# A change to a kernel

A Trainium2 kernel in raw Bass. Each change is traced through the code before it is run; then its result is given, and at the end why.

## The inputs

From the reference program:

~~~python
D_MODEL = 1024
BATCH = 1
SEQ = 1024
DEPTH = 1
N_MEM = 256
D_MIX = D_MODEL
D_RNN = D_MIX // 2
RNN_HEADS = 8
RNN_HEAD_DIM = D_RNN // RNN_HEADS
CONV_WIDTH = 4
LRU_C = 8.0
D_POOL = D_MIX // 4
POOL_WINDOWS = (2, 4, 8, 16)
POOL_GROUPS = len(POOL_WINDOWS)
POOL_GROUP_DIM = D_POOL // POOL_GROUPS
MAX_WINDOW = max(POOL_WINDOWS)
D_XATTN = D_MIX // 4
XATTN_HEADS = 4
XATTN_HEAD_DIM = D_XATTN // XATTN_HEADS
D_IN = 2 * D_RNN + D_POOL + D_XATTN
N_EXPERTS = 32
TOP_K = 4
D_FF = D_MODEL
SWIGLU_ALPHA = 1.702
SWIGLU_LIMIT = 7.0
MOE_BLOCK = 128
RMS_EPS = 1e-6
kernel_name = "hymba_rglru_pool_memxattn_moe"
_drawn_inputs = setup_inputs
def setup_inputs(seed: int = 0) -> dict:
    key = jax.random.key(seed)
    ks = jax.random.split(key, 24)
    f32 = jnp.float32
    L = DEPTH
    def nrm(k, shape, scale):
        return jax.random.normal(k, shape, f32) * scale
    a_c = jax.random.uniform(ks[9], (L, D_RNN), f32, 0.9, 0.999)
    a0 = a_c ** (1.0 / LRU_C)
    lru_lambda = jnp.log(a0) - jnp.log1p(-a0)
    return {
        "x": nrm(ks[0], (BATCH, SEQ, D_MODEL), 1.0),
        "mem": nrm(ks[1], (BATCH, N_MEM, D_MODEL), 1.0),
        "norm_mix_g": 1.0 + nrm(ks[2], (L, D_MODEL), 0.02),
        "w_in": nrm(ks[3], (L, D_MODEL, D_IN), D_MODEL ** -0.5),
        "conv_w": nrm(ks[4], (L, CONV_WIDTH, D_RNN), CONV_WIDTH ** -0.5),
        "conv_b": nrm(ks[5], (L, D_RNN), 0.01),
        "w_rg_a": nrm(ks[6], (L, RNN_HEADS, RNN_HEAD_DIM, RNN_HEAD_DIM), RNN_HEAD_DIM ** -0.5),
        "b_rg_a": nrm(ks[7], (L, D_RNN), 0.01),
        "w_rg_i": nrm(ks[8], (L, RNN_HEADS, RNN_HEAD_DIM, RNN_HEAD_DIM), RNN_HEAD_DIM ** -0.5),
        "b_rg_i": nrm(ks[10], (L, D_RNN), 0.01),
        "lru_lambda": lru_lambda,
        "w_pool": nrm(ks[11], (L, POOL_GROUPS, POOL_GROUP_DIM, POOL_GROUP_DIM), POOL_GROUP_DIM ** -0.5),
        "pool_scale": 1.0 + nrm(ks[12], (L, D_POOL), 0.1),
        "mem_norm_g": 1.0 + nrm(ks[13], (L, D_MODEL), 0.02),
        "w_mem_kv": nrm(ks[14], (L, D_MODEL, 2 * D_XATTN), D_MODEL ** -0.5),
        "w_out": nrm(ks[15], (L, D_MIX, D_MODEL), D_MIX ** -0.5),
        "norm_ffn_g": 1.0 + nrm(ks[16], (L, D_MODEL), 0.02),
        "w_router": nrm(ks[17], (L, D_MODEL, N_EXPERTS), D_MODEL ** -0.5),
        "b_router": nrm(ks[18], (L, N_EXPERTS), 0.01),
        "w_gu": nrm(ks[19], (L, N_EXPERTS, D_MODEL, 2 * D_FF), D_MODEL ** -0.5),
        "b_gu": nrm(ks[20], (L, N_EXPERTS, 2 * D_FF), 0.01),
        "w_down": nrm(ks[21], (L, N_EXPERTS, D_FF, D_MODEL), D_FF ** -0.5),
        "b_down": nrm(ks[22], (L, N_EXPERTS, D_MODEL), 0.01),
        "final_norm_g": 1.0 + nrm(ks[23], (D_MODEL,), 0.02),
    }
def setup_inputs(seed=0):
    import zlib
    import numpy as np
    out = dict(_drawn_inputs(seed))
    spreads = {}
    factors = {'b_rg_a': 52.001,
     'b_rg_i': 31.595,
     'mem_norm_g': 4.605,
     'b_gu': 8.0,
     'b_down': 8.0,
     'final_norm_g': 8.448,
     'b_router': 2.97}
    for name, (base, spread) in spreads.items():
        noise = np.random.default_rng([zlib.crc32(name.encode()), seed]).standard_normal(out[name].shape)
        drawn = base * np.exp(spread * noise) if base else spread * noise
        out[name] = __import__('jax').numpy.asarray(drawn.astype(out[name].dtype))
    for name, factor in factors.items():
        out[name] = (out[name] * factor).astype(out[name].dtype)
    return out
~~~

## The kernel

This version passes the check below. Parts that the changes do not touch are left out, as marked.

~~~python
import concourse.bass as bass
import numpy as np
from concourse import mybir
from contextlib import ExitStack
F32 = mybir.dt.float32
F32R = mybir.dt.float32r
I32 = mybir.dt.int32
U32 = mybir.dt.uint32
ALU = mybir.AluOpType
ACT = mybir.ActivationFunctionType
AX = mybir.AxisListType
P = 128
SEQ, D = 1024, 1024
TT, KT = SEQ // P, D // P
HALF = 512
N_MEM = 256
MT = N_MEM // P
D_RNN, D_POOL, D_XATTN = 512, 256, 256
D_IN = 2 * D_RNN + D_POOL + D_XATTN
RT, PT_ = D_RNN // P, D_POOL // P
CONV = 4
POOL_WINDOWS = (2, 4, 8, 16)
PAD = max(POOL_WINDOWS)
HEADS, HD = 4, 64
E, TOPK = 32, 4
FF = D
EPS = 1e-6
LRU_C = 8.0
SWIGLU_ALPHA, SWIGLU_LIMIT = 1.702, 7.0
UNIT = 256
TAIL = P // 2
CAP = SEQ
UNITS_PER_E = CAP // UNIT
DUMP = P
ROWS = SEQ + DUMP
# ... lines 36 to 43 stand in the diff
    eng.wait_ge(sem, value)
    eng.sem_inc(held, 1)
def ring_value(item, slots):
    return 16 * (item // slots + 1)
def mixer_phase(nc, dram, scratch, shared):
    ctx = ExitStack()
    with ctx:
        start = {"raw": shared["raw_start"]}
        def sb(name, shape, dt=F32):
            tensor = ctx.enter_context(nc.sbuf_tensor(name, shape, dt))
            start[name] = nc.sbuf_base - int(np.prod(shape[1:])) * 4
            return tensor
        def split_in(name, shape, of, byte=0):
            return nc.alloc_sbuf_tensor_at(name, shape, F32R, offset=start[of] + byte)
        def sem(name):
            return ctx.enter_context(nc.semaphore(name))
        raw, utab, ps = shared["raw"], shared["utab"], shared["ps"]
        def bank(i, n=1):
# ... lines 62 to 68 stand in the diff
        w_in_split = [split_in(f"w_in_split{i}", [P, 2, KT, P], "mixedT", (RT + 2 * i) * SEQ * 4) for i in range(2)]
        region_c = sb("region_c", [P, 3 * (PAD + SEQ) + 4 * SEQ])
        def c_tile(i):
            if i < 3:
                return region_c[:, i * (PAD + SEQ):(i + 1) * (PAD + SEQ)]
            o = 3 * (PAD + SEQ) + (i - 3) * SEQ
            return region_c[:, o:o + SEQ]
        u_pad, r_pad, i_pad = c_tile(0), c_tile(1), c_tile(2)
        uc, a_t, m_t, g_t = c_tile(3), c_tile(4), c_tile(5), c_tile(6)
        x2 = [c_tile(0)[:, 0:D], c_tile(1)[:, 0:D]]
        h2 = [c_tile(2)[:, 0:D], c_tile(3)]
        h2T = [c_tile(4).rearrange("p (k t) -> p k t", k=KT), c_tile(5).rearrange("p (k t) -> p k t", k=KT)]
        g2_row = c_tile(6)
        region_d = sb("region_d", [P, KT * 2 * D_XATTN + KT * N_MEM])
        w_kv_sb = region_d[:, 0:KT * 2 * D_XATTN].rearrange("p (k n) -> p k n", k=KT)
        memnT = region_d[:, KT * 2 * D_XATTN:].rearrange("p (k m) -> p k m", k=KT)
        prob = region_d[:, 0:2 * D].rearrange("p (b h m) -> p b h m", b=2, h=HEADS)
        probT = region_d[:, 2 * D:4 * D].rearrange("p (b h c t) -> p b h c t", b=2, h=HEADS, c=MT)
        qT = region_d[:, 4 * D:4 * D + 2 * SEQ].rearrange("p (c t) -> p c t", c=2)
        mixed_hi = [split_in(f"mixed_hi{i}", [P, KT, P], "w_in_sb", i * D * 4) for i in range(2)]
        mixed_lo = [split_in("mixed_lo0", [P, KT, P], "w_in_sb", 2 * D * 4), split_in("mixed_lo1", [P, KT, P], "region_d")]
        kT = sb("kT", [P, 2, N_MEM])
        v_sb = sb("v_sb", [P, MT, D_XATTN])
        ident = sb("ident", [P, P])
        lower = sb("lower", [P, P])
        ones = sb("ones", [P, P])
        blockdiag = sb("blockdiag", [P, 10, P])
        vrows = sb("vrows", [64, P])
        vec = sb("vec", [P, V_N])
        small = sb("small", [P, 64])
        lam = sb("lam", [P, 8, RT])
        inv_w = sb("inv_w", [P, PT_, PAD])
        iota_e = sb("iota_e", [P, E])
        iota_p = sb("iota_p", [P, 1])
        tokid = sb("tokid", [P, TT], I32)
        empty = a_t[:, 0:2 * UNIT].bitcast(I32).rearrange("p (s w) -> p s w", w=2)
        w_r_sb = sb("w_r_sb", [P, KT, E])
        b_r_row = sb("b_r_row", [P, E])
        logits = sb("logits", [P, E])
        top8 = sb("top8", [P, 8])
        idx8 = sb("idx8", [P, 8], U32)
        idxf = sb("idxf", [P, TOPK])
        onehot = sb("onehot", [P, TOPK, E])
        picked = sb("picked", [P, TOPK, E])
        mask = sb("mask", [P, E])
        run = sb("run", [P, E])
        slotm = sb("slotm", [P, E])
        slotf = sb("slotf", [P, TOPK])
        sloti = sb("sloti", [P, TT, TOPK], I32)
        entry = sb("entry", [P, TT, TOPK, 2], I32)
        gexp = sb("gexp", [P, TOPK])
        cnt = sb("cnt", [P, 8, E])
        ucol = sb("ucol", [P, 12])
        mx = sb("mx", [P, 4, HEADS])
        ss, ms, sd, rs = (small[:, i * 10:(i + 1) * 10] for i in range(4))
        ss2, ms2, sd2, rs2 = (small[:, 40 + i * 2:42 + i * 2] for i in range(4))
        rows_in = [sem(f"rows_in{i}") for i in range(7)]
        w_in_in = [sem(f"w_in_in{i}") for i in range(3)]
        vrows_in, bd_in, kv_in, wout_in, router_in = (sem(n) for n in ("vrows_in", "bd_in", "kv_in", "wout_in", "router_in"))
        gain_in = sem("gain_in_ffn")
        consts, bd_zero, zero_set, zero_out, table_set = (sem(n) for n in ("consts", "bd_zero", "zero_set", "zero_out", "table_set"))
        vecT_ready, vec_done, lam_abs, lam_exp, lam_done, inv_done = (sem(n) for n in ("vecT_ready", "vec_done", "lam_abs", "lam_exp", "lam_done", "inv_done"))
        ss_done, ms_done, sd_done, xn_done, xT_ready, xT_done = (sem(n) for n in ("ss_done", "ms_done", "sd_done", "xn_done", "xT_ready", "xT_done"))
        proj_ready, kv_ready, kv_done = (sem(n) for n in ("proj_ready", "kv_ready", "kv_done"))
        u_done, pu_done, conv_done, gates_ready, sig_done, tanh_done, neg_done, mult_done, gelu_done, rnn_done = (
            sem(n) for n in ("u_done", "pu_done", "conv_done", "gates_ready", "sig_done", "tanh_done", "neg_done", "mult_done", "gelu_done", "rnn_done"))
        pads_zero, d_done, pool_ready, pool_done, q_done = (sem(n) for n in ("pads_zero", "d_done", "pool_ready", "pool_done", "q_done"))
        s_ready, nmax_done, exp_done, prob_done, pT_ready, pT_done, o_ready, o_done = (
            sem(n) for n in ("s_ready", "nmax_done", "exp_done", "prob_done", "pT_ready", "pT_done", "o_ready", "o_done"))
        out_ready, x2_done, ss2_done, ms2_done, sd2_done, h2_done, h2T_ready, h2T_done = (
            sem(n) for n in ("out_ready", "x2_done", "ss2_done", "ms2_done", "sd2_done", "h2_done", "h2T_ready", "h2T_done"))
        stored = [sem("stored0"), sem("stored1")]
        logits_ready, logits_done, top_done, gexp_done, mask_done, rank_ready, slot_done, scattered = (
            sem(n) for n in ("logits_ready", "logits_done", "top_done", "gexp_done", "mask_done", "rank_ready", "slot_done", "scattered"))
        ucol_done, utab_ready = sem("ucol_done"), sem("utab_ready")
        x_hi_done, w_in_scaled, w_in_hi_done, w_in_lo_done = (sem(n) for n in ("x_hi_done", "w_in_scaled", "w_in_hi_done", "w_in_lo_done"))
        w_out_hi_done, w_out_lo_done, mixed_hi_done, mixed_lo_done = (
            sem(n) for n in ("w_out_hi_done", "w_out_lo_done", "mixed_hi_done", "mixed_lo_done"))
        dve_step, pool_step = sem("dve_step"), sem("pool_step")
        NORMED = TT + MT
# ... lines 149 to 160 left out
        def _(sp):
# ... lines 162 to 190 left out
            sp.dma_start(landing, dram["w_out"][0].rearrange("(k p) n -> p k n", p=P)).then_inc(wout_in, 16)
# ... lines 192 to 201 left out
            for j in range(RAW):
# ... lines 203 to 208 left out
        def _(pool):
# ... lines 210 to 249 left out
            pool.iota(empty[:, :, 0].rearrange("p (b s) -> p b s", b=2), [[0, 2], [1, P]], base=SEQ,
# ... lines 251 to 253 left out
            pool.dma_start(scratch["acc"][SEQ:ROWS, :], r_pad[:, 0:D]).then_inc(zero_out, 16)
            pool.dma_start(scratch["h2"][SEQ:ROWS, :], r_pad[:, 0:D]).then_inc(zero_out, 16)
# ... lines 256 to 272 left out
        def _(act):
# ... lines 274 to 311 left out
            def u_evac(c):
                if c:
                    act.wait_ge(conv_done, c)
                for h in range(2):
                    act.wait_ge(proj_ready, 4 * c + h + 1)
                    nc.scalar.activation(u_pad[:, PAD + h * HALF:PAD + (h + 1) * HALF], bank(2 * ((2 * c) % 2) + h)[:, 0, :],
# ... lines 318 to 320 left out
            for c in range(RT):
# ... lines 322 to 324 left out
                for h in range(2):
                    act.wait_ge(proj_ready, 4 * c + 2 + h + 1)
                    nc.scalar.activation(g_t[:, h * HALF:(h + 1) * HALF], bank(2 + h)[:, 0, :],
# ... lines 328 to 336 left out
                r_f, i_f = r_pad[:, 0:SEQ], i_pad[:, 0:SEQ]
# ... lines 338 to 347 left out
            for j in range(PT_):
# ... lines 349 to 354 left out
                for h in range(2):
                    act.wait_ge(proj_ready, 2 * n + h + 1)
                    nc.scalar.activation(u_pad[:, PAD + h * HALF:PAD + (h + 1) * HALF], bank(2 * (n % 2) + h)[:, 0, :],
                                         ACT.Copy).then_inc(pu_done, 1)
            for j in range(2):
                n = 2 * RT + PT_ + j
                for h in range(2):
                    act.wait_ge(proj_ready, 2 * n + h + 1)
                    nc.scalar.activation(qT[:, j, h * HALF:(h + 1) * HALF], bank(2 * (n % 2) + h)[:, 0, :],
# ... lines 364 to 385 left out
            def w_out_hi(k):
                act.wait_ge(wout_in, 16)
                nc.scalar.activation(hi_part[:, k, :], landing[:, k, :], ACT.Copy).then_inc(w_out_hi_done, 1)
# ... lines 389 to 434 left out
        def _(dve):
# ... lines 436 to 467 left out
            def w_out_lo(k):
                dve.wait_ge(w_out_hi_done, k + 1)
                V.tensor_tensor(lo_part[:, k, :], landing[:, k, :], hi_part[:, k, :].bitcast(F32), ALU.subtract)\
# ... lines 471 to 513 left out
            r_f, i_f = r_pad[:, 0:SEQ], i_pad[:, 0:SEQ]
            def conv(c):
                dve.wait_ge(u_done, 2 * c + 2)
                tap = [vec[:, V_CONVW + w * RT + c:V_CONVW + w * RT + c + 1] for w in range(CONV)]
                link(V.tensor_scalar(uc, u_pad[:, PAD:PAD + SEQ], tap[CONV - 1], vec[:, V_CONVB + c:V_CONVB + c + 1],
                                     ALU.mult, ALU.add))
                for w in range(CONV - 1):
                    ins = V.scalar_tensor_tensor(uc, u_pad[:, U0 + w:U0 + w + SEQ], tap[w], uc, ALU.mult, ALU.add)
# ... lines 522 to 551 left out
            for j in range(PT_):
                w_in_lo(2 * RT + 2 + j)
                dve.wait_ge(pu_done, 2 * j + 2)
                W = PAD + SEQ
# ... lines 556 to 680 left out
        def _(pe):
# ... lines 682 to 694 left out
            def project(n):
                pe.wait_ge(w_in_lo_done, n + 1)
                w_hi, w_lo = (w_in_split[n % 2][:, i, :, :] for i in range(2))
                for h in range(2):
# ... lines 699 to 708 left out
                    acc, cols = bank(2 * (n % 2) + h)[:, 0, :], slice(h * HALF, (h + 1) * HALF)
# ... lines 710 to 726 left out
            def gates(c):
# ... lines 728 to 733 left out
                for g in range(2):
                    for h in range(2):
                        last = T.matmul(bank(4 + 2 * g + h)[:, 0, :], blockdiag[:, g * RT + c, :],
                                        uc[:, h * HALF:(h + 1) * HALF], start=True, stop=True)
# ... lines 738 to 744 left out
            def pool_map(j):
# ... lines 746 to 748 left out
                for h in range(2):
                    last = T.matmul(bank(4 + 2 * j + h)[:, 0, :], blockdiag[:, 2 * RT + j, :],
                                    m_t[:, h * HALF:(h + 1) * HALF], start=True, stop=True)
# ... lines 752 to 805 left out
            def out_project(t):
# ... lines 807 to 811 left out
                for k in range(KT):
# ... lines 813 to 815 left out
                    for h in range(2):
                        acc, cols = bank(2 * (t % 2) + h)[:, 0, :], slice(h * HALF, (h + 1) * HALF)
# ... lines 818 to 852 left out
def load_half(sp, dram, shared, expert, j):
    at = bass.ds(expert, 1) if not isinstance(expert, int) else slice(expert, expert + 1)
    c, h = j // 2, j % 2
    ks = slice(h * HALFK, (h + 1) * HALFK)
    slot, signal = shared["raw"][:, j % RAW, :, :], shared["raw_in"][j % RAW]
# ... lines 858 to 863 left out
    else:
        w = dram["w_down"][0, at].rearrange("a (k p) n -> p (a k) n", p=P)
        lo = (c - GU_CH) * HALF
        for g in range(2):
            part = slice(h * HALFK + g * HALFK // 2, h * HALFK + (g + 1) * HALFK // 2)
            sp.dma_start(slot[:, g * HALFK // 2:(g + 1) * HALFK // 2, :], w[:, part, lo:lo + HALF]).then_inc(signal, 16)
def expert_phase(nc, dram, scratch, shared):
    ctx = ExitStack()
    with ctx:
        def sb(name, shape, dt=F32):
            return ctx.enter_context(nc.sbuf_tensor(name, shape, dt))
        def sem(name):
            return ctx.enter_context(nc.semaphore(name))
        raw, utab, ps, raw_in = shared["raw"], shared["utab"], shared["ps"], shared["raw_in"]
        w_hi = sb("w_hi", [P, SPLIT, HALFK, HALF], F32R)
        w_lo = sb("w_lo", [P, SPLIT, HALFK, HALF], F32R)
# ... lines 880 to 885 left out
        gu = sb("gu", [P, 2, 2, HALF])
        sg = sb("sg", [P, 2, 2, HALF // 2])
# ... lines 888 to 908 left out
        def unit_value(eng, row, u, top):
            return eng.value_load(utab[0:1, bass.ds(u + row * P, 1)], min_val=0, max_val=top)
        def n_units(eng):
            return eng.value_load(utab[0:1, 3 * P:3 * P + 1], min_val=1, max_val=E + TOPK * SEQ // UNIT)
        @block.sync
        def _(sp):
            n = n_units(sp)
            with sp.Fori(0, n) as u:
                expert = unit_value(sp, 0, u, E - 1)
                after = unit_value(sp, 0, u + 1, E - 1)
                for j in range(RAW, RAW + 2 * CH):
                    hold(sp, lo_done, 2 * CH * u + j - RAW + 1, held["sp"])
# ... lines 921 to 926 left out
        def _(pool):
# ... lines 928 to 958 left out
            load_list(next_list, unit_value(pool, 1, 0, E * CAP - UNIT), next_in)
# ... lines 960 to 965 left out
            gather(unit_value(pool, 2, 0, 2))
            pool.dma_start(y[0:1, :, :].rearrange("p b n -> p (b n)"), dram["b_gu"][0, bass.ds(unit_value(pool, 0, 0, E - 1), 1)])\
                .then_inc(b_gu_in, 16)
            pool.wait_ge(x_in, 32)
            for i in range(2):
                pool.dma_start(stand_in[:, :], scratch["table"][0:1, :]).then_inc(added, 16)
                pool.wait_ge(added, 16 * (i + 1))
            pool.wait_ge(b_gu_in, 16)
            gate_up_bias_spread(y)
            with pool.Fori(0, n) as u:
                expert = unit_value(pool, 0, u, E - 1)
                expert_next = unit_value(pool, 0, u + 1, E - 1)
                row0 = unit_value(pool, 1, u, E * CAP - UNIT)
                row0_next = unit_value(pool, 1, u + 1, E * CAP - UNIT)
                two = unit_value(pool, 2, u, 2)
                two_next = unit_value(pool, 2, u + 1, 2)
                for c in range(GU_CH):
                    par = c % 2
                    hold(pool, sig_done, 2 * (GU_CH * u + c + 1), held["pool"])
                    def swiglu(nb, c=c, par=par):
                        gate, up = gu[:, par, 0:nb, 0:Q], gu[:, par, 0:nb, Q:2 * Q]
                        G.tensor_tensor(gate, gate, sg[:, par, 0:nb, :], ALU.mult).then_inc(pool_step, 1)
                        pool.wait_ge(pool_step, GU_CH * u + c + 2)
                        G.tensor_tensor(up, up, gate, ALU.mult).then_inc(h_done, 1)
                    with pool.If(two > 0):
                        swiglu(2)
                    with pool.Else():
                        swiglu(1)
                    if c == 0:
                        hold(pool, x_in, 32 * (u + 1), held["pool"])
                        load_list(next_list, row0_next, next_in)
                        hold(pool, added, 32 * u + 32, held["pool"])
                        load_list(this_list, row0, this_in)
                        pool.dma_start(y[0:1, 0, :], dram["b_down"][0, bass.ds(expert, 1)]).then_inc(b_dn_in, 16)
                    if c == 1:
                        hold(pool, next_in, 16 * (u + 2), held["pool"])
                        hold(pool, xT_ready, KT // 2 * (u + 1), held["pool"])
                        gather(two_next)
                        hold(pool, b_dn_in, 16 * (u + 1), held["pool"])
                        G.partition_broadcast(b_dn_row[:, :], y[0:1, 0, :]).then_inc(b_dn_done, 1)
                hold(pool, xT_ready, KT // 2 * (u + 2), held["pool"])
                gate_up_bias(expert_next)
                hold(pool, b_gu_in, 16 * (u + 2), held["pool"])
                gate_up_bias_spread(x_rows)
                hold(pool, y_gated, DN_CH * (u + 1), held["pool"])
                def add_second(rows):
                    pool.indirect_dma_start(
                        out=scratch["acc"], out_offset=bass.IndirectOffsetOnAxis(ap=this_list[0:rows, 1, 0:1], axis=0),
                        in_=y[0:rows, 1, :], in_offset=None, compute_op=ALU.add).then_inc(added, 16)
                with pool.If(two > 0):
                    with pool.If(two > 1):
                        add_second(P)
                    with pool.Else():
                        add_second(TAIL)
                with pool.Else():
                    pool.dma_start(stand_in[:, :], scratch["table"][0:1, :]).then_inc(added, 16)
                pool.indirect_dma_start(
                    out=scratch["acc"], out_offset=bass.IndirectOffsetOnAxis(ap=this_list[:, 0, 0:1], axis=0),
                    in_=y[:, 0, :], in_offset=None, compute_op=ALU.add).then_inc(added, 16)
            hold(pool, added, 32 * n + 32, held["pool"])
            hold(pool, x_in, 32 * (n + 1), held["pool"])
            hold(pool, next_in, 16 * (n + 1), held["pool"])
        @block.scalar
        def _(act):
            n = n_units(act)
            def split_hi(j):
                nc.scalar.activation(w_hi[:, j % SPLIT, :, :], raw[:, j % RAW, :, :], ACT.Copy).then_inc(hi_done, 1)
            def x_hi(nb):
                def emit(g):
                    nc.scalar.activation(rounded(xT, g, nb),
                                         transposed(6 + g % 2, nb),
                                         ACT.Copy).then_inc(xT_hi_done, 1)
                return emit
            def next_x(base, two, groups):
                with act.If(two > 0):
                    for g in groups:
                        act.wait_ge(xT_ready, base + g + 1)
                        x_hi(2)(g)
                with act.Else():
                    for g in groups:
                        act.wait_ge(xT_ready, base + g + 1)
                        x_hi(1)(g)
            act.preload_act_table(ACT.Sigmoid)
            for j in range(SPLIT):
                if j == RAW:
                    next_x(0, unit_value(act, 2, 0, 2), range(KT // 2))
                act.wait_ge(raw_in[j % RAW], 32 * (j // RAW + 1))
                split_hi(j)
            with act.Fori(0, n) as u:
                two = unit_value(act, 2, u, 2)
                two_next = unit_value(act, 2, u + 1, 2)
                def sigmoid(c):
                    hold(act, gmin_done, 2 * (GU_CH * u + c) + 1, held["act"])
                    def for_nb(nb):
                        up = gu[:, c % 2, 0:nb, Q:2 * Q]
                        nc.scalar.activation(sg[:, c % 2, 0:nb, :], gu[:, c % 2, 0:nb, 0:Q], ACT.Sigmoid,
                                             scale=SWIGLU_ALPHA).then_inc(sig_done, 1)
                        act.wait_ge(gmin_done, 2 * (GU_CH * u + c) + 2)
                        nc.scalar.activation(up, up, ACT.Copy, bias=1.0).then_inc(sig_done, 1)
                    with act.If(two > 0):
                        for_nb(2)
                    with act.Else():
                        for_nb(1)
                def h_hi(c):
                    hold(act, hT_ready, GU_CH * u + c + 1, held["act"])
                    for_nb = lambda nb: nc.scalar.activation(
                        rounded(hT, c, nb),
                        transposed(4 + c % 2, nb),
                        ACT.Copy).then_inc(hT_hi_done, 1)
                    with act.If(two > 0):
                        for_nb(2)
                    with act.Else():
                        for_nb(1)
                def gate_y(c):
                    i = c - GU_CH
                    hold(act, y_biased, DN_CH * u + i + 1, held["act"])
                    cols = slice(i * HALF, (i + 1) * HALF)
                    gates = this_list[:, :, 1].bitcast(F32)
                    hold(act, this_in, 16 * (u + 1), held["act"])
                    with act.If(two > 0):
                        nc.scalar.activation(y[:, 1, cols], y[:, 1, cols], ACT.Copy, scale=gates[:, 1:2])
                        nc.scalar.activation(y[:, 0, cols], y[:, 0, cols], ACT.Copy, scale=gates[:, 0:1]).then_inc(y_gated, 1)
                    with act.Else():
                        nc.scalar.activation(y[:, 0, cols], y[:, 0, cols], ACT.Copy, scale=gates[:, 0:1]).then_inc(y_gated, 1)
                def refill(c, h):
                    j = 2 * (c + AHEAD) + h
                    def emit():
                        act.wait_ge(mm_done, 2 * (CH * u + c) + h + 1)
                        act.wait_ge(raw_in[j % RAW], 32 * 2 * CH // RAW * u + 32 * (j // RAW + 1))
                        split_hi(j)
                    if j < 2 * CH:
                        emit()
                    else:
                        with act.If(u + 1 < n):
                            emit()
                for c in range(CH):
                    if c == GU_CH:
                        h_hi(c - 1)
                        next_x(KT // 2 * (u + 1), two_next, (0, 1))
                    if c == CH - 1:
                        next_x(KT // 2 * (u + 1), two_next, (2, 3))
                    refill(c, 0)
                    if c == CH - 1:
                        gate_y(c - 1)
                    if 0 < c < GU_CH:
                        h_hi(c - 1)
                    if c == GU_CH - 1:
                        sigmoid(c)
                    refill(c, 1)
                    if c < GU_CH - 1:
                        sigmoid(c)
                gate_y(CH - 1)
        @block.vector
        def _(dve):
            V = nc.vector
            n = n_units(dve)
            dve.sem_inc(acc_free, 2)
            dve.sem_inc(hT_lo_done, 1)
            def split_lo(j, before):
                dve.wait_ge(hi_done, before + j + 1)
                V.tensor_tensor(w_lo[:, j % SPLIT, :, :], raw[:, j % RAW, :, :], w_hi[:, j % SPLIT, :, :].bitcast(F32),
                                ALU.subtract).then_inc(lo_done, 1)
            def remainders(buf, pair, bank, two, signal, wait):
                def sub(rows, b0, nb, at):
                    cols = buf[:, 2 * pair:2 * pair + 2, :]
                    hi = cols.rearrange("p k (b s t) -> p k b s t", b=2, s=2)[:, :, b0:b0 + nb, 0, 0:rows]
                    out = cols[:, :, at:at + rows].unsqueeze(2) if nb == 1 else \
                        cols.rearrange("p k (b s t) -> p k b s t", b=2, s=2)[:, :, :, 1, :]
                    return V.tensor_tensor(out, transposed(bank, 2)[:, :, b0:b0 + nb, 0:rows], hi.bitcast(F32), ALU.subtract)
                wait()
                if two == 2:
                    sub(P, 0, 2, P).then_inc(signal, 1)
                else:
                    if two == 1:
                        sub(TAIL, 1, 1, 2 * P + TAIL)
                    sub(P, 0, 1, P).then_inc(signal, 1)
            def per_blocks(two, emit):
                with dve.If(two > 0):
                    with dve.If(two > 1):
                        emit(2)
                    with dve.Else():
                        emit(1)
                with dve.Else():
                    emit(0)
            def next_x(base, two, groups):
                def emit(case):
                    for g in groups:
                        remainders(xT, g, 6 + g % 2, case, xT_lo_done, lambda g=g: dve.wait_ge(xT_hi_done, base + g + 1))
                per_blocks(two, emit)
            for j in range(SPLIT):
                if j == RAW:
                    next_x(0, unit_value(dve, 2, 0, 2), range(KT // 2))
                split_lo(j, 0)
            with dve.Fori(0, n) as u:
                two = unit_value(dve, 2, u, 2)
                two_next = unit_value(dve, 2, u + 1, 2)
                def evacuate(c):
                    hold(dve, mm_done, 2 * (CH * u + c) + 2, held["dve"])
                    if c < GU_CH:
                        if c == 0:
                            hold(dve, b_gu_done, u + 1, held["dve"])
                        if c >= 2:
                            hold(dve, hT_ready, GU_CH * u + c - 1, held["dve"])
                        bias = b_gu_row[:, :, c * Q:(c + 1) * Q]
                        dst = lambda nb: gu[:, c % 2, 0:nb, :]
                    else:
                        if c == GU_CH:
                            hold(dve, b_dn_done, u + 1, held["dve"])
                            hold(dve, added, 32 * u + 32, held["dve"])
                        i = c - GU_CH
                        bias = b_dn_row[:, i * HALF:(i + 1) * HALF].rearrange("p (g q) -> p g q", g=2)
                        dst = lambda nb: y[:, 0:nb, i * HALF:(i + 1) * HALF]
                    def biased(out, acc, bias, nb):
                        return V.tensor_tensor(out.rearrange("p b (g q) -> p b g q", g=2),
                                               acc.rearrange("p b (g q) -> p b g q", g=2),
                                               bias.unsqueeze(1).broadcast_to([bias.shape[0], nb, 2, HALF // 2]), ALU.add)
                    acc = ps[:, 2 * (c % 2):2 * (c % 2) + 2, :]
                    def clip(nb):
                        gate, up = gu[:, c % 2, 0:nb, 0:Q], gu[:, c % 2, 0:nb, Q:2 * Q]
                        V.tensor_scalar(gate, gate, SWIGLU_LIMIT, None, ALU.min).then_inc(gmin_done, 1)
                        V.tensor_scalar(up, up, -SWIGLU_LIMIT, SWIGLU_LIMIT, ALU.max, ALU.min).then_inc(gmin_done, 1)
                    def finish(nb):
                        if c >= GU_CH:
                            V.engine_nop().then_inc(y_biased, 1)
                        if c < GU_CH:
                            dve.wait_ge(acc_free, CH * u + c + 3)
                            clip(nb)
                    with dve.If(two > 0):
                        with dve.If(two > 1):
                            biased(dst(2), acc, bias, 2).then_inc(acc_free, 1)
                            dve.sem_inc(tail_step, 1)
                        with dve.Else():
                            tail = dst(2)[0:TAIL, 1:2, :]
                            biased(tail, acc[TAIL:P, 1:2, :], bias[TAIL:P], 1).then_inc(tail_step, 1)
                            biased(dst(1), acc[:, 0:1, :], bias, 1)
                            dve.wait_ge(tail_step, CH * u + c + 1)
                            V.tensor_tensor(tail, acc[0:TAIL, 1:2, :], tail, ALU.add).then_inc(acc_free, 1)
                        finish(2)
                    with dve.Else():
                        biased(dst(1), acc[:, 0:1, :], bias, 1).then_inc(acc_free, 1)
                        dve.sem_inc(tail_step, 1)
                        finish(1)
                def h_lo(c):
                    hold(dve, hT_hi_done, GU_CH * u + c + 1, held["dve"])
                    per_blocks(two, lambda case: remainders(hT, c, 4 + c % 2, case, hT_lo_done, lambda: None))
                def refill(c, h):
                    j = 2 * (c + AHEAD) + h
                    if j < 2 * CH:
                        split_lo(j, 2 * CH * u)
                    else:
                        with dve.If(u + 1 < n):
                            split_lo(j, 2 * CH * u)
                for c in range(CH):
                    if c == GU_CH:
                        h_lo(c - 1)
                        next_x(KT // 2 * (u + 1), two_next, (0, 1))
                    if c == CH - 1:
                        next_x(KT // 2 * (u + 1), two_next, (2, 3))
                    refill(c, 0)
                    evacuate(c)
                    if 0 < c < GU_CH:
                        h_lo(c - 1)
                    refill(c, 1)
        @block.tensor
        def _(pe):
            T = nc.tensor
            n = n_units(pe)
            def transpose_x(base, two, after_unit, groups=range(KT // 2)):
                for g in groups:
                    if g >= 2 or after_unit:
                        pe.wait_ge(xT_lo_done, base + g - 1)
                    def block_of(b, g=g):
                        for j in range(2):
                            last = T.transpose(ps[:, 6 + g % 2, (2 * j + b) * P:(2 * j + b + 1) * P],
                                               x_rows[:, b, (2 * g + j) * P:(2 * g + j + 1) * P], ident[:, :])
                        return last
# ... lines 1242 to 1246 left out
            transpose_x(0, unit_value(pe, 2, 0, 2), False)
            with pe.Fori(0, n) as u:
                two = unit_value(pe, 2, u, 2)
                two_next = unit_value(pe, 2, u + 1, 2)
                def part(c, b, ks):
                    xs = xT if c < GU_CH else hT
                    out = ps[:, 2 * (c % 2) + b, :]
                    for k in ks:
                        slot, kk = (2 * c + k // HALFK) % SPLIT, k % HALFK
# ... lines 1256 to 1260 left out
                def tail_part(c, ks):
                    xs = xT if c < GU_CH else hT
                    out = ps[:, 2 * (c % 2) + 1, :]
                    for k in ks:
                        slot, kk = (2 * c + k // HALFK) % SPLIT, k % HALFK
# ... lines 1266 to 1268 left out
                def steps(c, ks):
                    pe.wait_ge(lo_done, 2 * CH * u + 2 * c + ks[0] // HALFK + 1)
# ... lines 1271 to 1290 left out
                first_half, second_half = range(HALFK), range(HALFK, KT)
# ... lines 1292 to 1302 left out
                steps(GU_CH, range(HALFK, KT - 2))
# ... lines 1304 to 1312 left out
def final_phase(nc, dram, scratch, out):
    ctx = ExitStack()
    with ctx:
        def sb(name, shape, dt=F32):
            return ctx.enter_context(nc.sbuf_tensor(name, shape, dt))
        def sem(name):
            return ctx.enter_context(nc.semaphore(name))
# ... lines 1320 to 1358 left out
def hymba_moe_kernel(nc, dram, out):
# ... lines 1360 to 1364 left out
    with ExitStack() as ctx:
        shared = {
            "raw": ctx.enter_context(nc.sbuf_tensor("raw_weights", [P, RAW, HALFK, HALF], F32)),
            "raw_start": nc.sbuf_base - RAW * HALFK * HALF * 4,
            "utab": ctx.enter_context(nc.sbuf_tensor("unit_table", [1, 4 * P], I32)),
            "ps": ctx.enter_context(nc.psum_tensor("ps", [P, 8, HALF], F32)),
            "raw_in": [ctx.enter_context(nc.semaphore(f"raw_in{i}")) for i in range(RAW)],
# ... lines 1372 to 1378 left out
def kernel(**inputs):
# ... lines 1380 to 1389 left out
    out = nc.dram_tensor("out_rows", (1, SEQ, D), _mybir.dt.float32, kind="ExternalOutput").ap()
# ... lines 1391 to 1393 left out
~~~

## The check

Each version is built for the chip and then run in the instruction-level simulator with its race detector on. The run must end, and the outputs must be finite and agree with the reference within bounds. A version can fail by a data race, a semaphore race, a deadlock, NaN or inf, wrong values, a read of memory that it has not written, or a refusal by the build. The simulator fills memory that was never written with NaN and refuses most reads of bytes that still belong to an earlier tile.

## Change 1, to the kernel above

~~~diff
--- before.py
+++ after.py
@@ -36,8 +36,8 @@
 GU_CH, DN_CH = 4, 2
 CH = GU_CH + DN_CH
 HALFK = KT // 2
-RAW = 4
-SPLIT = 6
+RAW = 6
+SPLIT = 4
 AHEAD = SPLIT // 2
 V_CONVW, V_CONVB, V_BA, V_BI, V_LAM, V_PS, V_GMIX, V_GMEM, V_N = 0, 16, 20, 24, 28, 32, 34, 42, 50
 def hold(eng, sem, value, held):
@@ -62,7 +62,7 @@
             return ps[:, i:i + n, :]
         rows = sb("rows", [P, 3, D])
         hi_part = sb("hi_part", [P, KT, SEQ], F32R)
-        landing = raw[:, :, :, :].rearrange("p r k n -> p (r k n)").rearrange("p (k t) -> p k t", k=KT)
+        landing = raw[:, 0:KT * SEQ // (HALFK * HALF), :, :].rearrange("p r k n -> p (r k n)").rearrange("p (k t) -> p k t", k=KT)
         lo_part = split_in("lo_part", [P, KT, SEQ], "raw")
         mixedT = sb("mixedT", [P, KT, SEQ])
         w_in_sb = sb("w_in_sb", [P, 3, KT, P])
~~~

### Trace

1. Hunk one: `RAW` goes 4 to 6 and `SPLIT` 6 to 4, so `AHEAD` falls from 3 to 2. `raw` becomes six slots of 4·512·4 = 8192 B, `raw_in` becomes six semaphores, and `w_hi`/`w_lo` become four slots each. Hunk two: `landing` takes `raw[:, 0:KT * SEQ // (HALFK * HALF)]`.

2. The landing view: 8·1024 // (4·512) = 4, so slots 0..3 give 8192 contiguous elements, which split into k=8 by t=1024 as before. `lo_part` sits at `start["raw"]` with 32768 B, the same four slots. `raw_start` subtracts `RAW * HALFK * HALF * 4` = 49152 right after `raw` is allocated, so it still names the start of `raw`.

3. Does the mixer phase still fit? Bytes per partition:
   - raw 49152, utab 2048, rows 12288, hi_part 32768, mixedT 32768, w_in_sb 12288: 141312.
   - region_c 28864, region_d 24576, kT and v_sb 4096: 198848.
   - ident, lower and ones 1536, blockdiag 5120, vrows 512: 206016.
   - vec 200, small 256, lam 128, inv_w 128, iota_e 128, iota_p 4, tokid 32, w_r_sb 1024, b_r_row 128, logits 128: 208172.
   - top8, idx8 and idxf 80, onehot and picked 1024, mask, run and slotm 384, slotf 16, sloti 128, entry 256, gexp 16, cnt 1024, ucol 48, mx 64: 211212.

   The Trainium skill's SBUF page gives about 208 KiB usable, 212992 B. That leaves about 1,700 B, enough for rounding of the few odd-sized tensors. Allocations in lines left out cannot be counted. The expert phase gains 16 KiB in `raw` and gives back 32 KiB in `w_hi`/`w_lo`.

4. The raw ring: the mixer's `for j in range(RAW)` covers halves 0..5. In unit u, SP runs j = 6..17 with `hold(sp, lo_done, 2 * CH * u + j - RAW + 1, ...)`. At u=0, j=6 waits for 1, the release of half 0, which owned slot 0; j=11 waits for 6, and j=17 for 12. Since 12 % 6 = 0, the next unit's half 0 lands in slot 0. The reader's value is `32 * 2 * CH // RAW * u` = 64u plus `32 * (j // RAW + 1)`, matching two loads of 32 per slot and unit. The ring arithmetic agrees.

5. The split ring: `refill` uses j = 2(c+2)+h. At c=0, h=0, j=4 reuses split slot 0 after `mm_done` reaches 1; at c=5, h=1, j=15 belongs to the next unit, guarded by `u + 1 < n`. 12 % 4 = 0, so `% SPLIT` stays in phase with the matmul's `(2 * c + k // HALFK) % SPLIT`. DVE follows through `hi_done`. No collision shows.

6. The prologues of ACT and DVE: `for j in range(SPLIT):` with `if j == RAW: next_x(0, ...)`. Formerly j ran 0..5 and hit 4. Now j runs 0, 1, 2, 3 and RAW is 6. Is `next_x(0, ...)` ever called? On neither engine: the branch is decided in Python while the program is written, so both calls vanish.

7. What depended on them? The ACT call did `act.wait_ge(xT_ready, ...)` and raised `xT_hi_done`; the DVE call raised `xT_lo_done`. On PE, `transpose_x(0, unit_value(pe, 2, 0, 2), False)` goes over g = 0..3. Groups 0 and 1 skip the wait because `if g >= 2 or after_unit` is false. At g=2, `pe.wait_ge(xT_lo_done, base + g - 1)` needs 1, while the count is 0.

8. Could a later `next_x` supply that count? ACT finishes its four splits (`hi_done` = 4), enters the loop and runs `refill(0, 0)`, whose `act.wait_ge(mm_done, 1)` needs a product from PE. Its first in-loop `next_x` comes at c == GU_CH. DVE enters `refill(0, 0)`, where `split_lo(4, 0)` needs `hi_done` 5, held by ACT. `dve.sem_inc(hT_lo_done, 1)` and the `acc_free` seed touch other semaphores. PE is stopped before its loop, so `mm_done` stays 0.

9. The others: Pool reaches `hold(pool, sig_done, 2 * (GU_CH * u + c + 1), ...)` needing 2, which only ACT's `sigmoid` raises. SP stops once `lo_done` stays at 4. The cycle is PE on DVE, DVE on ACT, ACT on PE; n is at least 1 by `min_val=1`, so every run enters it.

10. Weighing: space adds up on the printed lines and the ring counts agree. The vanished prologue call stalls PE at g=2 on any schedule, before any expert matmul, so missing `xT` values are never consumed. The forecast is a hang in the expert phase; a remaining risk is an allocation in unprinted lines exhausting the roughly 1,700 B first.

Verdict before the run: it deadlocks (chance of passing: 2 in 100).

### Result

The version deadlocked.

~~~text
DeadlockException: Deadlock detected!
simulate(): machine quiescent with 6 timeline(s) still parked — deadlock:
  Core 0: PE waits for DVE, DVE waits for ACT, ACT waits for PE.
  The program has branches, so an instruction said to be still to come may never run.
  Core 0: PE is stuck at I-4718 (CompareAndBranch, just before kernel.py:1239): xT_lo_done (Sem208) is 0 and must be >= 1. DVE I-4509 (TensorTensor, kernel.py:1134) would add 1, but comes 154 instructions after I-4253, where DVE is stuck; 11 more instructions would add to it.
  Core 0: DVE is stuck at I-4253 (TensorTensor, kernel.py:1126): hi_done (Sem195) is 4 and must be >= 5. ACT I-3874 (Activation, kernel.py:1032) would add 1, but comes 1 instruction after I-5643, where ACT is stuck; 11 more instructions would add to it.
  Core 0: ACT is stuck at I-5643 (FusedRegOps, just before kernel.py:1032): mm_done (Sem197) is 0 and must be >= 1. PE I-4823 (Matmult, kernel.py:1259) would add 1, but comes 60 instructions after I-4718, where PE is stuck; 11 more instructions would add to it.
  Core 0: PL is stuck at I-3624 (EventSemaphore, just before kernel.py:987): sig_done2 (Sem200) is 0 and must be >= 2. ACT I-3890 (Activation, kernel.py:1061) would add 1, but comes 8 instructions after I-5643, where ACT is stuck; 15 more instructions would add to it.
  Core 0: SP is stuck at I-3295 (EventSemaphore, just before kernel.py:869): lo_done (Sem196) is 4 and must be >= 5. DVE I-4253 (TensorTensor, kernel.py:1126) would add 1, but DVE is stuck at it; 11 more instructions would add to it.
~~~

## Trying a fix

Step 6 found the fault: with `RAW` at 6 and `SPLIT` at 4, `if j == RAW` never holds in either prologue. Hence `xT_lo_done` 0 against 1, `hi_done` 4 against 5 and `mm_done` 0 against 1. A repair must emit both `next_x(0, ...)` calls, at an index below `SPLIT`; `AHEAD` is half of it.

~~~diff
--- before.py
+++ after.py
@@ -1048,5 +1048,5 @@
             act.preload_act_table(ACT.Sigmoid)
             for j in range(SPLIT):
-                if j == RAW:
+                if j == AHEAD:
                     next_x(0, unit_value(act, 2, 0, 2), range(KT // 2))
                 act.wait_ge(raw_in[j % RAW], 32 * (j // RAW + 1))
@@ -1154,5 +1154,5 @@
                 per_blocks(two, emit)
             for j in range(SPLIT):
-                if j == RAW:
+                if j == AHEAD:
                     next_x(0, unit_value(dve, 2, 0, 2), range(KT // 2))
                 split_lo(j, 0)
~~~

ACT and DVE each handle halves 0 and 1, then the four groups of `xT`, then halves 2 and 3, so PE gets `xT_lo_done` and enters its loop. No buffer or count changes. In the loop, halves 10 and 11 come at c = 3, still ahead of chunk 5, and SP's last wait is 12n, which `lo_done` reaches. The remaining risk is PE's left-out order of chunks and transposes, now with a lead of two chunks. A pass is likely. Chance of passing: 87 in 100.

The patched version passed the check.

The run confirms that the two calls were the missing work, and that a lead of two chunks suffices for PE's order, which the try left open because those lines are left out (not run on a chip). The patch cures the fault and keeps the new depths. "at an index below `SPLIT`" is too narrow: calls placed after each prologue loop would be emitted too. Neither hunk was run alone.

## Why change 1 failed

The rule comes from the code: a call under a Python test that never holds emits no instruction, and a wait that counted on it stays unmet unless another increment can still reach it. Before the change j ran 0 to 5 and met `RAW = 4`. Both calls are needed, since DVE's call itself waits for `xT_hi_done`, which ACT's call raises. A chip would hang too: the Trainium skill's debugging page lists unsatisfiable semaphore waits as a cause of hangs (not run).

The trace in hindsight. The forecast was right. Step 6 decided it, and steps 7 to 9 followed it to the waits that the message reports.

Recounted, these hold: the mixer total of step 3 is 211212 B, about 1,700 B under about 208 KiB; `landing` takes 8·1024 // 2048 = 4 slots; the ring value is 32·12 // 6 = 64 per unit.

Steps 3 and 10 left allocations in unprinted lines open. The program was built and simulated, so space did not stop it. The patched version keeps the same ring constants and passed, which bears out the ring counts of steps 4 and 5 in the simulator.

To carry over. When a ring-depth constant changes, evaluate every Python test that compares a loop index with it; if work hangs on `j == RAW` inside `range(SPLIT)`, check that the index still reaches the value and which waits lose their increments if not.
